# A change to a kernel

A Trainium2 kernel in raw Bass. Each change is traced through the code before it is run; then its result is given, and at the end why.

## The inputs

From the reference program:

~~~python
D_MODEL = 1024
BATCH = 1
SEQ = 512
DEPTH = 2
EPS = 1e-6
ROPE_THETA = 10000.0
NEG = -1e30
TINY = 1e-30
Q_BLOCK = 128
NSA_HEADS = 8
NSA_KV_GROUPS = 2
NSA_HEAD_DIM = 64
CMP_BLOCK = 32
CMP_STRIDE = 16
CMP_HIDDEN = 4 * NSA_HEAD_DIM
SLC_BLOCK = 64
SLC_TOPK = 16
N_LOCAL_FORCED = 2
FORCE_BONUS = 1e4
SLC_Q_BLOCK = 64
WINDOW = 512
MLA_HEADS = 8
MLA_Q_LORA = 256
MLA_KV_LORA = 128
MLA_NOPE = 64
MLA_ROPE = 32
MLA_V = 64
D_FF = 4 * D_MODEL
NSA_Q_COLS = NSA_HEADS * NSA_HEAD_DIM
NSA_KV_COLS = 2 * NSA_KV_GROUPS * NSA_HEAD_DIM
NSA_GATE_COLS = 3 * NSA_HEADS
IN_SPLITS = (NSA_Q_COLS, NSA_KV_COLS, NSA_KV_COLS, NSA_KV_COLS, NSA_GATE_COLS,
             MLA_Q_LORA, MLA_KV_LORA, MLA_ROPE, D_MODEL, D_MODEL)
IN_COLS = sum(IN_SPLITS)
kernel_name = 'hybrid_nsa_mla_gated_block'
_gather_bg = jax.vmap(jax.vmap(lambda t, i: t[i]))
_drawn_inputs = setup_inputs
def setup_inputs(seed: int = 0) -> dict:
    key = jax.random.key(seed)
    ks = jax.random.split(key, 20)
    L = DEPTH
    hd = NSA_HEAD_DIM
    def nrm(k, shape, scale):
        return jax.random.normal(k, shape, jnp.float32) * scale
    def gain(k, shape):
        return 1.0 + nrm(k, shape, 0.02)
    return {
        'x': nrm(ks[0], (BATCH, SEQ, D_MODEL), 1.0),
        'attn_norm': gain(ks[1], (L, D_MODEL)),
        'w_in': nrm(ks[2], (L, D_MODEL, IN_COLS), D_MODEL ** -0.5),
        'cmp_pe': nrm(ks[3], (L, 2, CMP_BLOCK, hd), 0.1),
        'cmp_w1': nrm(ks[4], (L, 2, CMP_BLOCK * hd, CMP_HIDDEN), (CMP_BLOCK * hd) ** -0.5),
        'cmp_w2': nrm(ks[5], (L, 2, CMP_HIDDEN, hd), CMP_HIDDEN ** -0.5),
        'nsa_w_o': nrm(ks[6], (L, NSA_Q_COLS, D_MODEL), NSA_Q_COLS ** -0.5),
        'mla_q_norm': gain(ks[7], (L, MLA_Q_LORA)),
        'mla_kv_norm': gain(ks[8], (L, MLA_KV_LORA)),
        'mla_w_uq': nrm(ks[9], (L, MLA_Q_LORA, MLA_HEADS * (MLA_NOPE + MLA_ROPE)), MLA_Q_LORA ** -0.5),
        'mla_w_ukv': nrm(ks[10], (L, MLA_KV_LORA, MLA_HEADS * (MLA_NOPE + MLA_V)), MLA_KV_LORA ** -0.5),
        'mla_w_o': nrm(ks[11], (L, MLA_HEADS * MLA_V, D_MODEL), (MLA_HEADS * MLA_V) ** -0.5),
        'w_out': nrm(ks[12], (L, D_MODEL, D_MODEL), D_MODEL ** -0.5),
        'mlp_norm': gain(ks[13], (L, D_MODEL)),
        'w_up': nrm(ks[14], (L, D_MODEL, D_FF), D_MODEL ** -0.5),
        'w_down': nrm(ks[15], (L, D_FF, D_MODEL), D_FF ** -0.5),
        'final_norm': gain(ks[16], (D_MODEL,)),
    }
def setup_inputs(seed=0):
    import zlib
    import numpy as np
    out = dict(_drawn_inputs(seed))
    spreads = {}
    factors = {'attn_norm': 8.0,
     'cmp_pe': 2.711,
     'mla_q_norm': 8.0,
     'mla_kv_norm': 8.0,
     'final_norm': 2.846}
    for name, (base, spread) in spreads.items():
        noise = np.random.default_rng([zlib.crc32(name.encode()), seed]).standard_normal(out[name].shape)
        drawn = base * np.exp(spread * noise) if base else spread * noise
        out[name] = jnp.asarray(drawn.astype(out[name].dtype))
    for name, factor in factors.items():
        out[name] = (out[name] * factor).astype(out[name].dtype)
    return out
~~~

## The kernel

This version passes the check below. Parts that the changes do not touch are left out, as marked.

~~~python
from contextlib import ExitStack
import concourse.bass as bass
from concourse import mybir
F32 = mybir.dt.float32
R32 = mybir.dt.float32r
BF16 = mybir.dt.bfloat16
ACT = mybir.ActivationFunctionType
ALU = mybir.AluOpType
AX = mybir.AxisListType
P = 128
L = 2
S = 512
D = 1024
KT = D // P
QT = S // P
HD = 64
HEADS = 8
PAIRS = HEADS // 2
N_CMP = (S - 32) // 16 + 1
NC = 32
EPS = 1e-6
TINY = 1e-30
NSA_SCALE = HD ** -0.5
MLA_SCALE = 96 ** -0.5
NGATE = 2 * KT
PREFIX = [("KC", 0), ("VC", 0), ("KS", 0), ("V", 0), ("KW", 0), ("V", 1), ("Q", 0), ("CQ", 0), ("Q", 1), ("CQ", 1),
          ("W1", 0), ("CQ", 2), ("W1", 1), ("Q", 2), ("W1", 2), ("MISC", 0), ("W1", 3), ("Q", 3), ("W1", 4), ("GATE", 0),
          ("GATE", 1), ("W1", 5), ("W2K", 0), ("GATE", 2), ("W1", 6), ("GATE", 3), ("W1", 7), ("GATE", 4), ("W2V", 0)]
FIRST_GATE, EARLY = 5, 12
DURING = [("GATE", i) for i in range(FIRST_GATE, EARLY)] + [("MLA", 0)] + [("GATE", i) for i in range(EARLY, NGATE)]
LATE = [("MLA", 1), ("MLA", 2), ("WA", 0), ("MLA", 3), ("WA", 1), ("WA", 2), ("WA", 3)]
UNITS = PREFIX + DURING + LATE
UNIT = {item: u for u, item in enumerate(UNITS)}
U_WB = len(UNITS)
U_OUT = U_WB + KT // 2
U_MLP = U_OUT + KT
QUARTERS = 4
U_QUARTER = 2 * KT
NU = U_MLP + QUARTERS * U_QUARTER
SMALL_UNITS = ("W1", "W2K", "W2V")
SMALL = [u for u, item in enumerate(UNITS) if item[0] in SMALL_UNITS]
BIG = [u for u in range(NU) if u not in SMALL]
SN = {u: n for n, u in enumerate(SMALL)}
BN = {u: b for b, u in enumerate(BIG)}
NS, NB = len(SMALL), len(BIG)
BN.update({NU + b: NB + b for b in range(2)})
SMALL_AT = {("CQ", 0): [0], ("CQ", 1): [1], ("CQ", 2): [2], ("Q", 2): [3], ("MISC", 0): [4], ("Q", 3): [5],
            ("GATE", 1): [7], ("GATE", 2): [8], ("GATE", 3): [9]}
def earlier(u):
    if u in SN:
        return SMALL[SN[u] - 2] if SN[u] >= 2 else -1
    return BIG[BN[u] - 2] if BN[u] >= 2 else BN[u] - 2
WUSED0 = 2
NSA_JOBS = [(t, e, br, qt) for t in range(PAIRS) for e in range(2) for br in range(2) for qt in reversed(range(QT))]
MLA_JOBS = [(t, e, 0, qt) for t in range(PAIRS) for e in range(2) for qt in reversed(range(QT))]
JOBS = NSA_JOBS + MLA_JOBS
NJ, NSA_NJ = len(JOBS), len(NSA_JOBS)
NHP = NJ // QT
NHEAD = 2 * HEADS
PT_STEP = 384
PT_LEN = 3 * PT_STEP + S
LAG_SUM, LAG_T, LAG_SPLIT, LAG_PV, LAG_O = 2, 4, 5, 7, 8
STEPS = NJ + LAG_O + 2
LATE_AT = {STEPS - 5: [0, 2], STEPS - 4: [1, 3], STEPS - 3: [4, 5]}
LATE_ROW = {m: j + 1 for m, j in ((2, NJ - 5), (3, NJ - 4), (4, NJ - 3), (5, NJ - 1))}
PROB_ROWS = [0, 1, 2, 3, 6]
PIECES = 4
FIRST_STEPS = [0, 0, 1, 1, 2, 3, 4, 5, 6, 7, 8, 9]
FILL = {i: [] for i in range(STEPS)}
FILL[10].append((("WT", 0), 0))
FILL[12].append((("WT", 1), 0))
for n in range(len(DURING) * PIECES):
    at = FIRST_STEPS[n] if n < 3 * PIECES else 11 + (n - 3 * PIECES) * 4 // 3
    FILL[at].append((DURING[n // PIECES], n % PIECES))
for item, steps in ((("MLA", 1), (65, 66, 67, 71)), (("MLA", 2), (73, 74, 75, 78)), (("WA", 0), (76, 77, 79, 80)),
                    (("MLA", 3), (81, 82, 83, 86)), (("WA", 1), (84, 85, 87, 88)), (("WA", 2), (90, 91, 93, 94)),
                    (("WA", 3), (96, 97, 98, 99))):
    for piece, i in enumerate(steps):
        FILL[i].append((item, piece))
FIRST_STEP = {item: min(i for i in FILL if (item, 0) in FILL[i]) for item in DURING + LATE}
LAST_STEP = {item: max(i for i in FILL if any(item == x for x, _ in FILL[i])) for item in DURING + LATE}
SPLIT_STEP = {}
for u in range(UNIT[DURING[0]] + 1, U_WB + 2):
    SPLIT_STEP[u] = max(FIRST_STEP[UNITS[u - 1]] if u <= U_WB else 0,
                        max([LAST_STEP.get(UNITS[v], -1) + 1 for v in BIG if v < min(u, U_WB) and (u - v) % 2 == 0], default=0))
def tile_of(item, piece):
    name, i = item
    if name == "MLA":
        return [("MQ", i, 0), ("MQ", i, 1), ("MK", i, 0), ("MV", i, 0)][piece]
    if name == "WA":
        return ("A", 2 * i + piece // 2)
    return item
def ends(item, piece):
    return not (item[0] == "GATE" and piece < PIECES - 1 or item[0] == "WA" and piece % 2 == 0)
FIRST_TILES = [("KC", 0), ("VC", 0), ("KS", 0), ("KW", 0), ("Q", 0), ("CQ", 0), ("Q", 1), ("CQ", 1), ("CQ", 2), ("Q", 2),
               ("CM", 0), ("MISC", 0), ("CB", 0), ("CB", 1), ("GT", 0), ("Q", 3), ("HT", 0), ("GATE", 0), ("GATE", 1),
               ("W2K", 0), ("GATE", 2), ("CS", 0), ("GATE", 3), ("CS", 1), ("GATE", 4), ("HT", 1), ("W2V", 0)]
ENDED = [(i, tile_of(*piece)) for i in range(STEPS) for piece in FILL[i] if ends(*piece)]
TILES = FIRST_TILES + [t for _, t in ENDED]
TILE = {t: g for g, t in enumerate(TILES)}
G_OUT = len(TILES)
G_MLP = G_OUT + KT
NG = G_MLP + QUARTERS * U_QUARTER
GFREE0 = KT + 4
EMPTY = {}
for i, t in ENDED:
    EMPTY[t] = max([i + 1] + list(EMPTY.values()))
# ... lines 108 to 112 left out
for n, t in enumerate(shared):
    BANK[t] = (n + 1 + BANK["GATE", FIRST_GATE - 1]) % 2
# ... lines 115 to 150 left out
def build(nc, units, units_n, params, x_in, tables, cf32, cmasks, gates_dram, out):
    ctx = ExitStack()
    with ctx:
# ... lines 154 to 222 left out
        def wslot(u):
            return narrow[:, SN[u] % 2] if u in SN else wsplit[:, BN[u] % 2]
        def staged(u):
            return stage_n[:, SN[u] % 2, :] if u in SN else stage[:, BN[u] % 2, :]
        def split_begins(eng, l, u, f=0):
            if u in SN:
                eng.wait_ge(s_wn[SN[u] % 2], l * (8 * NS) + (SN[u] // 2 + 1) * 16)
            else:
                eng.wait_ge(s_w[BN[u] % 2], l * (8 * NB) + f * (16 * KT) + (BN[u] // 2 + 1) * 16)
            eng.wait_ge(s_wused, l * NU + f * U_QUARTER + (earlier(u) + 1 + WUSED0))
        def split_rounded(eng, l, u, f=0):
            if u in SN:
                eng.wait_ge(s_whin, l * NS + (SN[u] + 1))
            else:
                eng.wait_ge(s_whi, l * NB + f * U_QUARTER + (BN[u] + 1))
        def split_done(eng, l, u, f=0):
            if u in SN:
                eng.wait_ge(s_wlon[SN[u] % 2], l * (NS // 2) + (SN[u] // 2 + 1))
            else:
                eng.wait_ge(s_wlo[BN[u] % 2], l * (NB // 2) + f * KT + (BN[u] // 2 + 1))
# ... lines 243 to 321 left out
        def _(sp):
# ... lines 323 to 333 left out
            with sp.Fori(0, L) as l:
                for u in range(U_MLP):
# ... lines 336 to 339 left out
                    if u in BN:
                        split_done(sp, l, u)
                        load(l * NB + (BN[u] + 2), BN[u] % 2)
# ... lines 343 to 345 left out
                with sp.Fori(0, QUARTERS * KT) as i:
                    for y in range(2):
                        b = BN[U_MLP] + y
# ... lines 349 to 351 left out
                sp.wait_ge(s_fin, m + 1)
                sp.dma_start(out[m], final[m]).then_inc(s_out, 16)
            for slot in range(2):
                sp.wait_ge(s_w[slot], 16 * (L * NB // 2 + 1))
                sp.wait_ge(s_wn[slot], 16 * (L * NS // 2 + 1))
            sp.wait_ge(s_out, 16 * KT)
        @block.gpsimd
        def _(pool):
            pool.dma_start(par_all[:, :], params).then_inc(s_params, 16)
            pool.memset(ones[:, :], 1.0).then_inc(s_init, 1)
            pool.memset(vblk[:, :, :, :].bitcast(F32), 0.0).then_inc(s_init, 1)
            pool.wait_ge(s_x[1], 16)
            pool.dma_start(constf[:, :, :], cf32).then_inc(s_const, 16)
            pool.dma_start(F[:, 4, 0:3 * P].rearrange("p (c n) -> p c n", c=3), cmasks).then_inc(s_const, 16)
            pool.dma_start(rope[:, :, :], tables).then_inc(s_const, 16)
            pool.wait_ge(s_const, 48)
            with pool.Fori(0, L) as l:
                def key_rest(br):
                    pool.wait_ge(s_rhi, l * 6 + (br + 1))
                    for gr in range(2):
                        src = F[64 * gr:64 * gr + 64, 4 + (br + 1) % 2, :]
                        for hf in range(2):
                            ins = pool.tensor_tensor(KN[64 * hf:64 * hf + 64, br, gr, 1, :], src,
                                                     KN[64 * gr:64 * gr + 64, br, gr, 0, :], ALU.subtract)
                    ins.then_inc(s_kl, 1)
                def scale(j):
                    pool.wait_ge(s_rsum, l * (NJ // 2) + (j // 2 + 1))
                    pool.sem_inc(s_stand, 1)
                    t, e, br, qt = JOBS[j]
                    p, col = prob(j, (qt + 1) * P), (1 + br) * HEADS + 2 * t + e
                    pool.tensor_scalar(p, p, rsum[:, j % 8:j % 8 + 1], gt[:, qt, col:col + 1] if j < NSA_NJ else 1.0,
                                       ALU.mult, ALU.mult).then_inc(s_scl, 1)
                def split_lo(u):
                    split_rounded(pool, l, u)
                    pool.tensor_tensor(wslot(u)[:, 1, :], staged(u), wslot(u)[:, 0, :], ALU.subtract)\
                        .then_inc(s_wlo[BN[u] % 2], 1)
                def store_gate(i):
                    pool.wait_ge(s_ty, l * NGATE + (i + 1))
                    pool.sem_inc(s_stand, 1)
                    pool.dma_start(gates_dram[i], Y[:, i % 2, :]).then_inc(s_gst[i % 2], 16)
                def output_rest(n, scaled):
                    half_ = slice(64 * (n % 2), 64 * (n % 2) + 64)
                    pool.wait_ge(s_scl, l * NJ + scaled)
                    pool.wait_ge(s_ofree, l * NHEAD + (n + 1))
                    pool.tensor_tensor(o_place(n, 1), F[half_, 5, :], F[half_, 4, :], ALU.add)\
                        .then_inc(s_olo, 1)
                    pool.wait_ge(s_olo, l * NHEAD + (n + 1))
                def mla_key_rest(p, scaled):
                    pool.wait_ge(s_scl, l * NJ + scaled)
                    u = max(v for v in SPLIT_STEP if SPLIT_STEP[v] <= FIRST_STEP["MLA", p])
                    split_done(pool, l, u)
                    pool.wait_ge(s_mhi, l * NMHI + (MHI["PE", p] + 1))
                    pool.tensor_tensor(MK[64:128, p % 2, :, 1, :], kpe[64:128, :].unsqueeze(1).broadcast_to([64, 2, S]),
                                       MK[64:128, p % 2, :, 0, :], ALU.subtract).then_inc(s_mlo, 1)
                    pool.wait_ge(s_mlo, l * NMLO + (MLO["PE", p] + 1))
                def mla_query_rest(p, e):
                    pool.wait_ge(s_mhi, l * NMHI + (MHI["MQ", p, e] + 1))
                    pool.tensor_tensor(MQ[:, p % 2, e, 1, :], E[:, e, :], MQ[:, p % 2, e, 0, :], ALU.subtract)\
                        .then_inc(s_mlo, 1)
                def load_gate(m):
                    pool.wait_ge(s_gst[m % 2], l * (16 * KT) + 16 * (m // 2 + 1))
                    if m < 2:
                        pool.wait_ge(s_clo, l * 3 + 3)
                    else:
                        pool.wait_ge(s_gfree, l * NG + (TILE["A", m - 2] + 1 + GFREE0))
                    pool.sem_inc(s_stand, 1)
                    pool.dma_start(E[:, 2 + m % 2, :], gates_dram[m]).then_inc(s_ald[m % 2], 16)
                def load_late_gate(m):
                    if m < 2:
                        pool.wait_ge(s_gst[m], (l + 1) * (16 * KT))
                        pool.wait_ge(s_gfree, l * NG + (TILE["A", 6 + m] + 1 + GFREE0))
                    elif m < 6:
                        pool.wait_ge(s_plo, l * NJ + LATE_ROW[m])
                    else:
                        pool.wait_ge(s_mab, l * KT + (m - 5))
                    pool.sem_inc(s_stand, 1)
                    pool.dma_start(late_gate[m % 6], gates_dram[KT + m]).then_inc(s_gld[m % 6], 16)
                split_lo(UNIT["V", 0])
                for br in range(2):
                    key_rest(br)
                pool.wait_ge(s_kl, l * 2 + 2)
                for i in range(FIRST_GATE):
                    store_gate(i)
                for i in range(STEPS):
                    for u in SPLIT_STEP:
                        if SPLIT_STEP[u] == i - 1:
                            split_lo(u)
                    if i % 2 == 0 and 0 <= i - LAG_SUM < NJ:
                        scale(i - LAG_SUM)
                        scale(i - LAG_SUM + 1)
                    j = i - LAG_O - 2
                    if 0 <= j < NJ - 1 and closes(j) is not None:
                        done = [u for u in SPLIT_STEP if SPLIT_STEP[u] < i]
                        if done:
                            split_done(pool, l, max(done))
                        output_rest(closes(j), min((i - LAG_SUM) // 2 * 2 + 2, NJ))
                    for p in range(2):
                        if FIRST_STEP["MLA", p] == i - 1:
                            mla_key_rest(p, (i - LAG_SUM) // 2 * 2 + 2)
                    for m in range(KT):
                        if EMPTY["A", m] == i + 4:
                            load_gate(m)
                    for t in EMPTY_AT[i - 2]:
                        if t[0] == "GATE":
                            store_gate(t[1])
                        if t[0] == "MQ":
                            mla_query_rest(t[1], t[2])
                    for m in LATE_AT.get(i, []):
                        load_late_gate(m)
                for u in range(U_WB + 2, U_OUT + 1):
                    split_lo(u)
                    if u - U_WB - 2 < 2:
                        load_late_gate(6 + u - U_WB - 2)
                with pool.Fori(0, QUARTERS) as f:
                    for m in range(KT):
                        pool.wait_ge(s_gfree, l * NG + f * U_QUARTER + (G_MLP + m + 1 + GFREE0))
                        if m >= 2:
                            pool.wait_ge(s_hlo, l * (QUARTERS * KT) + f * KT + (m - 1))
                        pool.tensor_tensor(F[:, m % 2, :], Y[:, m % 2, :], Y[:, m % 2, :], ALU.mult)\
                            .then_inc(s_hsq, 1)
        @block.scalar
        def _(act):
            def split_hi(l, u, f=0):
                split_begins(act, l, u, f)
                act.activation(wslot(u)[:, 0, :], staged(u), ACT.Copy).then_inc(s_whin if u in SN else s_whi, 1)
            def square(n, m, x_ready, gain):
                act.wait_ge(s_gfree, x_ready)
                if m >= 3:
                    act.wait_ge(s_sqadd, n * KT + (m - 1))
                act.activation(F[:, m % 2 if m > 0 else 2, :], x[:, m, :], ACT.Square).then_inc(s_sq, 1)
                act.activation(xg[:, 0, m, :], x[:, m, :], ACT.Copy, scale=gain).then_inc(s_xhi, 1)
            def root(n):
                act.wait_ge(s_ms, n + 1)
                act.activation(rc[:, 1, :], SB[1][:, 0:QT], ACT.Sqrt, scale=1.0 / D, bias=eps).then_inc(s_rms, 1)
            def spread(n):
                act.wait_ge(s_spread, n + 1)
                act.activation(rs[:, :], SB[0][:, :], ACT.Copy).then_inc(s_rs, 1)
            for i in range(4):
                act.dma_start(x[:, 2 * i:2 * i + 2, :], x_in[:, 2 * i:2 * i + 2, :]).then_inc(s_x[i], 16)
            act.wait_ge(s_eps, 1)
            act.activation(nmx[:, 0:1], eps, ACT.Sqrt)
            split_hi(0, 0)
            act.wait_ge(s_params, 16)
            for m in range(KT):
                act.wait_ge(s_x[m // 2], 16)
                square(0, m, GFREE0 - KT + (m + 1), par_all[:, PR_ATTN + m:PR_ATTN + m + 1])
            with act.Fori(0, L) as l:
                def emptied(t):
                    act.wait_ge(s_gfree, l * NG + (TILE[t] + 1 + GFREE0))
                def swap(r):
                    act.wait_ge(s_cosd, l * 7 + (r + 1))
                    if r >= 2:
                        act.wait_ge(s_roped, l * 7 + (r - 1))
                    for q in range(4):
                        o = q ^ 1
# ... lines 507 to 520 left out
                def v_hi():
                    act.wait_ge(s_rs, l * 2 + 1)
                    act.wait_ge(s_wused, l * NU + (UNIT["V", 1] + 1 + WUSED0))
# ... lines 524 to 528 left out
                def copies(kind):
# ... lines 530 to 532 left out
                    else:
                        emptied(("VC", 0))
# ... lines 535 to 599 left out
                def probs_hi(j):
                    hp, qt = j // QT, JOBS[j][3]
                    act.wait_ge(s_trans, l * NJ + (j + 1))
# ... lines 603 to 605 left out
                def exps(i):
                    w = (JOBS[i][3] + 1) * P
                    act.wait_ge(s_max, l * NJ + (i + 1))
                    act.activation(prob(i, w), score_tile(i), ACT.Exp, bias=nmx[:, i % 4:i % 4 + 1],
                                   accum_out=sums[:, i % 4:i % 4 + 1]).then_inc(s_exp, 1)
                def output_hi(j, n):
# ... lines 612 to 615 left out
                    if n == 6:
                        act.wait_ge(s_wused, l * NU + (UNIT["GATE", NGATE - 1] + 1 + WUSED0))
                    act.activation(F[half_, 4, :], O[n % 2][64:128, :], ACT.Copy)
                    act.activation(o_place(n, 0), O[n % 2][0:64, :], ACT.Copy).then_inc(s_ohi, 1)
                def gate_tanh(i):
                    emptied(("GATE", i))
                    act.activation(Y[:, i % 2, :], Y[:, i % 2, :], ACT.Tanh, scale=0.5).then_inc(s_ty, 1)
                def mla_begin(p):
                    act.wait_ge(s_scores, l * NJ + QK_AFTER[p])
# ... lines 625 to 646 left out
                for u, item in enumerate(PREFIX):
                    name, i = item
                    if u in BN and item != ("GATE", FIRST_GATE - 1):
                        split_hi(l, BIG[BN[u] + 2])
                    if u == 0:
                        spread(l * 2)
                    if name == "VC":
# ... lines 654 to 656 left out
                    if item == ("V", 0):
# ... lines 658 to 661 left out
                    if item == ("V", 1):
# ... lines 663 to 681 left out
                    if item == ("GATE", 0):
# ... lines 683 to 685 left out
                    if item == ("GATE", 2):
# ... lines 687 to 690 left out
                    if name == "GATE":
# ... lines 692 to 695 left out
                for i in range(STEPS):
                    if 0 <= i - LAG_SPLIT < NJ:
# ... lines 698 to 706 left out
                    if i < NJ:
# ... lines 708 to 716 left out
                    for t in EMPTY_AT[i - 1]:
                        if t[0] == "GATE":
# ... lines 719 to 722 left out
                    if 0 <= j < NJ and closes(j) is not None:
# ... lines 724 to 760 left out
        def _(dve):
            chain = Chain(dve, s_dvec)
            def split_lo(l, u, f=0):
                split_rounded(dve, l, u, f)
                dve.tensor_tensor(wslot(u)[:, 1, :], staged(u), wslot(u)[:, 0, :], ALU.subtract)\
                    .then_inc(s_wlon[SN[u] % 2] if u in SN else s_wlo[BN[u] % 2], 1)
# ... lines 767 to 786 left out
            split_lo(0, 0)
# ... lines 788 to 791 left out
            with dve.Fori(0, L) as l:
# ... lines 793 to 944 left out
                def max_of(i):
                    dve.wait_ge(s_scores, l * NJ + (i + 1))
                    if JOBS[i][3] == 0:
                        dve.wait_ge(s_exp, l * NJ + i)
                    dve.tensor_reduce(nmx[:, i % 4:i % 4 + 1], score_tile(i), AX.X, ALU.max, negate=True)\
                        .then_inc(s_max, 1)
                def sums_of(j):
                    dve.wait_ge(s_exp, l * NJ + (j + 2))
                    dve.reciprocal(rsum[:, j % 8:j % 8 + 2], sums[:, j % 4:j % 4 + 2]).then_inc(s_rsum, 1)
                def probs_lo(j):
                    slot, qt = (j // QT) % 2, JOBS[j][3]
                    dve.wait_ge(s_phi, l * NJ + (j + 1))
# ... lines 957 to 962 left out
                        .then_inc(s_ofree, 1)
                    if n == NHEAD - 1:
                        dve.wait_ge(s_ofree, l * NHEAD + NHEAD)
                        dve.wait_ge(s_olo, l * NHEAD + (NHEAD - 1))
                        dve.tensor_tensor(o_place(n, 1), F[half_, 5, :], F[half_, 4, :], ALU.add).then_inc(s_olo, 1)
                def mla_rotate(p, e):
                    if p > 0:
                        dve.wait_ge(s_mlo, l * NMLO + (MLO["MQ", p - 1, e] + 1))
                    dve.wait_ge(s_mready, l * 12 + (3 * p + e + 1))
                    dve.tensor_tensor(E[:, e, :], g_tile(("MQ", p, e))[:, :], tabM, ALU.mult).then_inc(s_gfree, 1)
                def gated_half(m):
                    if m % 2 == 0:
                        dve.wait_ge(s_first, l * 8 + (m // 2 + 1))
                    else:
                        dve.wait_ge(s_wused, l * NU + (UNIT["WA", m // 2] + 1 + WUSED0))
                    dve.wait_ge(s_ald[m % 2], l * 64 + 16 * (m // 2 + 1))
                    if m in (2, 3):
                        dve.wait_ge(s_gst[m % 2], (l + 1) * (16 * KT))
                    if m == 4:
                        own(("GATE", NGATE - 1))
                    if m == 5:
                        dve.wait_ge(s_mlo, l * NMLO + (MLO["PE", 1] + 1))
                    if m >= 6:
                        dve.wait_ge(s_mlo, l * NMLO + (MLO["MQ", 3, m - 6] + 1))
                    dve.scalar_tensor_tensor(half_out[m], E[:, 2 + m % 2, :], 1.0, g_tile(("A", m))[:, :], ALU.add,
                                             ALU.mult).then_inc(s_gfree, 1)
                def mla_k(p):
                    dve.wait_ge(s_mhi, l * NMHI + (MHI["MK", p, 0] + 1))
                    for e in range(2):
                        ins = dve.tensor_tensor(MK[0:64, p % 2, e, 1, :], g_tile(("MK", p, 0))[64 * e:64 * e + 64, :],
                                                MK[0:64, p % 2, e, 0, :], ALU.subtract)
                    ins.then_inc(s_gfree, 1)
                def mla_v(p):
                    dve.wait_ge(s_mhi, l * NMHI + (MHI["MV", p, 0] + 1))
                    src = g_tile(("MV", p, 0))[:, :].rearrange("p (a n) -> p a n", n=HD)
                    both = MV[p % 2][:, :, :, :].rearrange("p t e n -> p (t e) n")
                    dve.tensor_tensor(both[:, :, HD:P], src, both[:, :, 0:HD], ALU.subtract).then_inc(s_gfree, 1)
                def merged_lo(m):
                    dve.wait_ge(s_mghi, l * KT + (m + 1))
                    dve.tensor_tensor(H[:, 1, m, :], F[:, 6 + m % 2, :], H[:, 0, m, :], ALU.subtract).then_inc(s_mglo, 1)
                chain.restart()
                split_lo(l, 1)
                dve.wait_ge(s_xlo, l * 16 + 8)
                dve.tensor_copy(nextgain[:, :], par_all[:, bass.ds(l * NPAR + NPAR, KT)])
                dve.tensor_copy(par[:, 0:PR_QN], par_all[:, bass.ds(l * NPAR, PR_QN)])
                dve.tensor_scalar(par[:, PR_QN:PR_KVN], par_all[:, bass.ds(l * NPAR + PR_QN, 2)], MLA_SCALE, None, ALU.mult)
                dve.tensor_copy(par[:, PR_KVN:NPAR], par_all[:, bass.ds(l * NPAR + PR_KVN, NPAR - PR_KVN)]).then_inc(s_par, 1)
                dve.wait_ge(s_par, l + 1)
                norm_diagonals(l * 2)
                for u, item in enumerate(PREFIX):
                    name, i = item
                    if u == 0:
                        split_lo(l, BIG[2])
                        dve.wait_ge(s_rs, l * 2 + 1)
                        dve.tensor_tensor(cosR, cosN, rs[:, :], ALU.mult)
                        dve.tensor_tensor(sinR, sinN, rs[:, :], ALU.mult).then_inc(s_tab, 1)
                    if item in ROPED:
                        cosines(ROPED.index(item))
                    if name == "VC":
                        evac(item, item, E[:, 0, :])
                    if name == "CQ":
                        if i == 0:
                            dve.wait_ge(s_cc, l * 2 + 2)
                        if i == 1:
                            dve.wait_ge(s_tb, l * 2 + 2)
                        evac(item, item, E[:, i, :])
                    if name == "MISC":
                        evac(item, item, E[:, 5, :])
                        key_products()
                    if item == ("GATE", 0):
                        hidden_lo(0)
                    if item == ("GATE", 2):
                        kc_lo()
                    if name == "GATE":
                        if i >= 2:
                            dve.wait_ge(s_gst[i % 2], l * (16 * KT) + 16 * (i // 2))
                        evac(item, item, Y[:, i % 2, :])
                    if 0 < u and u in BN and item not in (("GATE", FIRST_GATE - 1), ("VC", 0)):
                        split_lo(l, BIG[BN[u] + 2])
                    if name == "VC":
                        blocks(0)
                    if name == "KS":
                        blocks_lo(0)
                    if item == ("V", 0):
                        blocks(1)
                    if name == "KW":
                        blocks_lo(1)
                    if item == ("V", 1):
                        v_lo()
                    if item == ("CQ", 0):
                        q_lo(0)
                    if item == ("CQ", 1):
                        q_lo(1)
                    if item == ("W1", 2):
                        c_diagonals()
                    if name == "MISC":
                        q_lo(2)
                        key_sum()
                        for c in range(3):
                            c_norm(c)
                    if item == ("Q", 3):
                        nsa_gates()
                        hidden_sum(0)
                        hidden(0)
                    if item in ROPED:
                        rotated(ROPED.index(item))
                    if item == ("GATE", 0):
                        split_lo(l, UNIT["W2K", 0])
                        q_lo(3)
                    if item == ("W1", 7):
                        hidden_sum(1)
                        hidden(1)
                    if item in (("GATE", 3), ("GATE", 4)):
                        compressed_max(i - 3)
                    for n in SMALL_AT.get(item, []):
                        split_lo(l, SMALL[n])
                for i in range(STEPS):
                    if i < NJ:
                        max_of(i)
                    if i % 2 == 0 and 0 <= i - LAG_SUM < NJ:
                        sums_of(i - LAG_SUM)
                    if 0 <= i - LAG_SPLIT < NJ:
                        probs_lo(i - LAG_SPLIT)
                    if i == 0:
                        hidden_lo(1)
                    if i == 3:
                        vc_lo()
                    for t in EMPTY_AT[i]:
                        name = t[0]
                        if name == "WT":
                            compressed_lo(t[1])
                        if name == "GATE":
                            dve.wait_ge(s_gst[t[1] % 2], l * (16 * KT) + 16 * (t[1] // 2))
                            evac(t, t, Y[:, t[1] % 2, :])
                        if name == "MQ":
                            mla_rotate(t[1], t[2])
                        if name == "MK":
                            mla_k(t[1])
                        if name == "MV":
                            mla_v(t[1])
                        if name == "A":
                            gated_half(t[1])
                    j = i - LAG_O - 1
                    if 0 <= j < NJ and closes(j) is not None:
                        output_lo(closes(j))
                    if 3 <= i < 9:
                        compressed_weights((i - 3) // 3, (i - 3) % 3)
                    if 11 <= i < 14:
                        c_lo(i - 11)
                for m in range(KT):
                    if m % 2 == 0:
                        dve.wait_ge(s_first, l * 8 + (4 + m // 2 + 1))
                    else:
                        dve.wait_ge(s_wused, l * NU + (U_WB + m // 2 + 1 + WUSED0))
                    late_gate_here(dve, l, m)
# ... lines 1118 to 1121 left out
                    if m == KT - 2:
                        split_lo(l, U_OUT + 1)
# ... lines 1124 to 1127 left out
                for m in range(KT):
# ... lines 1129 to 1131 left out
                    split_lo(l, U_OUT + m + 2)
                    norm_sum(l * 2 + 1, m, par[:, PR_MLP + m:PR_MLP + m + 1])
                def up(f):
                    for m in range(KT):
                        if isinstance(f, int) and m == 0:
                            norm_diagonals(l * 2 + 1)
                            split_lo(l, U_MLP + m + 2, f)
# ... lines 1139 to 1142 left out
                        if not (isinstance(f, int) and m == 0):
                            split_lo(l, U_MLP + m + 2, f)
# ... lines 1145 to 1147 left out
                def down(f, k, splits=True):
                    dve.wait_ge(s_wused, l * NU + f * U_QUARTER + (U_MLP + KT + k + 1 + WUSED0))
                    dve.tensor_tensor(x[:, k, :], x[:, k, :], last_tile(k)[:, :], ALU.add).then_inc(s_gfree, 1)
                    if splits:
                        split_lo(l, U_MLP + KT + k + 2, f)
# ... lines 1153 to 1181 left out
        def _(pe):
# ... lines 1183 to 1205 left out
            with pe.Fori(0, L) as l:
# ... lines 1207 to 1216 left out
                def values_of(hf):
                    u = UNIT["V", hf]
# ... lines 1219 to 1316 left out
                def gate(i, piece):
                    u, dst = UNIT["GATE", i], g_tile(("GATE", i))[:, :]
                    if piece == 0:
                        unit(u)
                        free(("GATE", i))
# ... lines 1322 to 1343 left out
                def gate_ahead(i):
                    project(("GATE", i), (lambda k: compressed_scores(i - 3, k)) if i in (3, 4) else None)
                for item in PREFIX:
                    name, i = item
                    if name == "V":
# ... lines 1349 to 1356 left out
                    elif name == "GATE":
# ... lines 1358 to 1363 left out
                    elif name == "VC":
# ... lines 1365 to 1374 left out
                    if item == ("GATE", 0):
# ... lines 1376 to 1389 left out
                def scores(i):
# ... lines 1391 to 1393 left out
                    if i % QT == 0 and i > 0:
                        pe.wait_ge(s_exp, l * NJ + (i - 2))
                    elif i >= 2:
                        pe.wait_ge(s_exp, l * NJ + (i - 1))
                    if i >= NSA_NJ and qt == QT - 1:
                        pe.wait_ge(s_mlo, l * NMLO + (MLO["MQ", t, e] + 1))
                        emptied(("MK", t, 0))
                    products(i, True)
                    if qt > 1:
                        pe.matmul(score_tile(i)[:, qt * P:qt * P + P], identb, causal, start=False, stop=True,
                                  skip_group_check=True).then_inc(s_scores, 1)
                    else:
                        products(i + 1, False)
                        bank = SB[(3 * (i // QT) + 2) % 2]
                        pe.matmul(bank[:, P:3 * P], identb, causal.unsqueeze(1).broadcast_to([P, 2, P]), start=False,
                                  stop=True, skip_group_check=True).then_inc(s_scores, 2)
                def turn(j):
                    pe.wait_ge(s_scl, l * NJ + (j + 1))
                    if j >= 2:
                        pe.wait_ge(s_plo, l * NJ + (j - 1))
                    else:
                        pe.wait_ge(s_gfree, l * NG + (LAST_T[j] + 1 + GFREE0))
                    for kt in range(JOBS[j][3] + 1):
                        ins = pe.transpose(TP[j % 2][:, kt * P:(kt + 1) * P], prob(j, S)[:, kt * P:(kt + 1) * P], ident)
                    ins.then_inc(s_trans, 1)
                def values(j):
                    t, e, br, kt = JOBS[j]
                    nsa, slot = j < NSA_NJ, (j // QT) % 2
                    n = (0 if nsa else HEADS) + 2 * t + e
                    dst = O[n % 2]
                    opens = kt == QT - 1 and br == 0
                    pe.wait_ge(s_plo, l * NJ + (j + 1))
                    if opens and n == 1:
                        emptied(("WT", 1))
                    if opens and n >= 2:
                        pe.wait_ge(s_ofree, l * NHEAD + (n - 1))
                    if opens and not nsa and e == 0:
                        emptied(("MV", t, 0))
                    if nsa and br == 1 and kt == 0:
                        gr, b = t // 2, 2 * (t % 2) + e
                        emptied(("WT", gr))
                        for c in range(2):
                            pe.matmul(dst[:, :], vblk[:, gr, b, :], pcT[:, gr, c, :], start=False, stop=False,
                                      skip_group_check=True)
                    v = VN[:, kt, br, t // 2, :] if nsa else MV[t % 2][:, kt, e, :]
                    for c in range(2):
                        ins = pe.matmul(dst[:, kt * P:S], v, PT[:, slot, c, kt * S:(kt + 1) * S - kt * P],
                                        start=opens and c == 0, stop=closes(j) is not None and c == 1,
                                        skip_group_check=True)
                    if kt == 0:
                        ins.then_inc(s_pv, 1)
                def nsa_half(i, piece):
                    u, m = UNIT["WA", i], 2 * i + piece // 2
                    if piece == 0:
                        unit(u)
                        pe.wait_ge(s_olo, l * NHEAD + HEADS)
                    if piece % 2 == 0:
                        free(("A", m))
                    for k in (2 * (piece % 2), 2 * (piece % 2) + 1):
                        ins = three(g_tile(("A", m))[:, :], wtile(u, 4 * (m % 2) + k), rows(on if k < 3 else xg, k),
                                    k == 0, k == 3)
                    if piece % 2 == 1:
                        ins.then_inc(s_first if m % 2 == 0 else s_wused, 1)
                def between(item, piece):
                    name, i = item
                    if name == "GATE":
                        gate(i, piece)
                    elif name == "MLA":
                        mla(i, piece)
                    elif name == "WA":
                        nsa_half(i, piece)
                    else:
                        weights_T(i)
                pe.wait_ge(s_vlo, l + 1)
                pe.wait_ge(s_kl, l * 2 + 2)
                pe.wait_ge(s_rlo, l * 4 + 4)
                for i in range(STEPS):
                    if i < NJ:
                        scores(i)
                    if i == 0:
                        hidden_T(1)
                    if i == 2:
                        compressed_values()
                    for piece in FILL[i]:
                        between(*piece)
                    if 0 <= i - LAG_PV < NJ:
                        values(i - LAG_PV)
                    if 0 <= i - LAG_T < NJ:
                        turn(i - LAG_T)
                def mla_half(m, ks):
                    for k in ks:
                        ins = three(b_tile(m)[:, :], wtile(U_WB + m // 2, 4 * (m % 2) + k), rows(xg, 4 + k), k == 0, k == 3)
                    if k == 3:
                        ins.then_inc(s_first if m % 2 == 0 else s_wused, 1)
                pe.wait_ge(s_olo, l * NHEAD + (NHEAD - 2))
                unit(U_WB)
                for m in range(2):
                    mla_half(m, range(3))
                unit(U_WB + 1)
                mla_half(2, range(3))
                pe.wait_ge(s_olo, l * NHEAD + NHEAD)
                for m in range(2):
                    mla_half(m, (3,))
                mla_half(2, (3,))
                mla_half(3, range(4))
                for m in range(4, KT):
                    if m % 2 == 0:
                        unit(U_WB + m // 2)
                    if m >= 4:
                        pe.wait_ge(s_mab, l * KT + (m - 3))
                    mla_half(m, range(4))
                def out_tile(m, ks):
                    for k in ks:
                        if m == 0:
                            pe.wait_ge(s_mglo, l * KT + (k + 1))
                        ins = three(last_tile(m)[:, :], wtile(U_OUT + m, k), rows(H, k), k == 0, k == KT - 1)
                    if k == KT - 1:
                        ins.then_inc(s_wused, 1)
                def out_ready(m):
                    unit(U_OUT + m)
                    pe.wait_ge(s_gfree, l * NG + (BEFORE[G_OUT + m] + 1 + GFREE0))
                out_ready(0)
                out_tile(0, range(KT - 2))
                out_ready(1)
                out_tile(1, range(KT // 2))
                out_tile(0, range(KT - 2, KT))
                out_tile(1, range(KT // 2, KT))
                for m in range(2, KT):
                    out_ready(m)
                    out_tile(m, range(KT))
                def up(f):
                    for m in range(KT):
                        u = U_MLP + m
                        split_done(pe, l, u, f)
                        pe.wait_ge(s_gfree, l * NG + f * U_QUARTER + (G_MLP + m + 1 + GFREE0 - 4))
                        before = None
                        if isinstance(f, int) and m == 0:
                            before = lambda k: pe.wait_ge(s_xlo, l * 16 + (8 + k + 1))
                        if isinstance(f, int) and m == 1:
                            before = lambda k: spread(l * 2 + 1) if k == 5 else None
                        tile(last_tile(m)[:, :], u, xg, before)
                        if isinstance(f, int) and m == 0:
                            mean_square(l * 2 + 1)
                def down(f):
                    for m in range(KT):
                        u = U_MLP + KT + m
                        split_done(pe, l, u, f)
                        pe.wait_ge(s_gfree, l * NG + f * U_QUARTER + (G_MLP + KT + m + 1 + GFREE0 - 4))
                        tile(last_tile(m)[:, :], u, H,
                             (lambda k: pe.wait_ge(s_hlo, l * (QUARTERS * KT) + f * KT + (k + 1))) if m == 0 else None)
                up(0)
                with pe.Fori(0, QUARTERS - 1) as f:
                    down(f)
                    up(f + 1)
                down(QUARTERS - 1)
            mean_square(L * 2)
            for half in range(2):
                cols = slice(256 * half, 256 * half + 256)
                pe.wait_ge(s_diag, L * 2 + (half + 1))
                if half == 1:
                    pe.wait_ge(s_rms, L * 2 + 1)
                pe.matmul(SB[half][:, cols], ones[:, :], F[:, 3, cols], start=True, stop=True).then_inc(s_spread, 1)
def _columns(w, cols):
    import numpy as np
    w = w[:, cols]
    return np.ascontiguousarray(w.reshape(-1, P, w.shape[1]).transpose(1, 0, 2)).reshape(P, -1)
def _units(w):
# ... lines 1561 to 1564 left out
    for l in range(L):
        wi, w1, w2 = w["w_in"][l], w["cmp_w1"][l], w["cmp_w2"][l]
        def put(u, slab):
            dst = narrow[l * NS + SN[u]] if u in SN else slabs[l * NB + BN[u]]
# ... lines 1569 to 1574 left out
        put(UNIT["V", 0], v[:, 0:1024])
        put(UNIT["V", 1], v[:, 1024:2048])
        put(UNIT["KC", 0], _columns(wi, r(512, 640)))
        put(UNIT["VC", 0], _columns(wi, r(640, 768)))
# ... lines 1579 to 1582 left out
        for i in range(2 * KT):
            put(UNIT["GATE", i], _columns(wi, r(1720 + 128 * i, 1848 + 128 * i)))
# ... lines 1585 to 1652 left out
~~~

## The check

Each version is built for the chip and then run in the instruction-level simulator with its race detector on. The run must end, and the outputs must be finite and agree with the reference within bounds. A version can fail by a data race, a semaphore race, a deadlock, NaN or inf, wrong values, a read of memory that it has not written, or a refusal by the build. The simulator fills memory that was never written with NaN and refuses most reads of bytes that still belong to an earlier tile.

## Change 1, to the kernel above

~~~diff
--- before.py
+++ after.py
@@ -26,7 +26,7 @@
 PREFIX = [("KC", 0), ("VC", 0), ("KS", 0), ("V", 0), ("KW", 0), ("V", 1), ("Q", 0), ("CQ", 0), ("Q", 1), ("CQ", 1),
           ("W1", 0), ("CQ", 2), ("W1", 1), ("Q", 2), ("W1", 2), ("MISC", 0), ("W1", 3), ("Q", 3), ("W1", 4), ("GATE", 0),
           ("GATE", 1), ("W1", 5), ("W2K", 0), ("GATE", 2), ("W1", 6), ("GATE", 3), ("W1", 7), ("GATE", 4), ("W2V", 0)]
-FIRST_GATE, EARLY = 5, 12
+FIRST_GATE, EARLY = 4, 12
 DURING = [("GATE", i) for i in range(FIRST_GATE, EARLY)] + [("MLA", 0)] + [("GATE", i) for i in range(EARLY, NGATE)]
 LATE = [("MLA", 1), ("MLA", 2), ("WA", 0), ("MLA", 3), ("WA", 1), ("WA", 2), ("WA", 3)]
 UNITS = PREFIX + DURING + LATE
~~~

### Trace

1. One hunk: `FIRST_GATE, EARLY = 4, 12`, formerly 5.
   - `DURING` gains ("GATE", 4) in front.
   - This feeds `UNITS`, `UNIT`, `BIG`, `BN`, `NB`, `NU`, `FILL`, `TILES`, `TILE`, `SPLIT_STEP` and the bank choice `BANK["GATE", FIRST_GATE - 1]`.
   - It moves the skip `item != ("GATE", FIRST_GATE - 1)` on ACT and DVE, and shortens `store_gate` on Pool to i = 0..3.
   - `PREFIX` and `FIRST_TILES` are untouched.

2. Unit numbers. `PREFIX` has 29 entries; ("GATE", 3) is u=25, ("GATE", 4) is u=27 and ("W2V", 0) is u=28. `DURING` now begins with ("GATE", 4) at u=29, so that item appears twice. `UNIT = {item: u ...}` keeps the last, so `UNIT["GATE", 4]` = 29. `U_WB` goes from 48 to 49, `NU` from 124 to 125. With `NS` = 10, `NB` goes from 114 to 115.

3. Big indices. Before u=25 stand eight small units (seven W1 and W2K), so BN[25]=17. Before u=27 stand nine, so BN[27]=18. Unit 28 is small, so BN[29]=19 and BN[30]=20.

4. Does the fill overflow? `len(DURING) * PIECES` is 52, and n=51 gives 11 + 39*4//3 = 63, while `STEPS` is 106. It fits.

5. Who splits BN 19, the weights in unit 29? In the prefix each big item splits `BIG[BN[u] + 2]`. The first trip, u=0, splits BN 2. A middle trip, ("GATE", 2) at u=23, has BN 16 and splits BN 18. ("GATE", 3), BN 17, should split BN 19, but both ACT and DVE now skip it. ("GATE", 4), BN 18, is no longer skipped and asks for BN 20. Pool's `SPLIT_STEP` begins at `UNIT[DURING[0]] + 1` = 30, which is BN 20 again. The printed calls thus leave BN 19 out and name BN 20 twice.

6. What does PE require at the prefix's GATE 4? `gate_ahead(4)` calls `project(("GATE", 4), ...)`. The body of `project` is left out, but it is given the item and no unit number, and the printed `gate` looks up `UNIT["GATE", i]`. By that lookup the unit is 29. `split_done` for it waits `s_wlo[1]` >= 19//2 + 1 = 10. Odd splits BN 1, 3, ..., 17 give 9 increments. The tenth would have to come from BN 19 or a later odd unit.

7. Can another engine supply it? ACT at ("GATE", 4) runs `split_hi(l, BIG[20])`. `split_begins` waits `s_wused` >= earlier(30) + 1 + 2 = 27 + 3 = 30. That needs PE to have used unit 27, the very item at which PE is waiting. DVE's low half of BN 20 waits `s_whi` >= 21, while ACT has rounded only BN 0..18, a count of 19. DVE also puts `evac` of GATE 4 in front of it. Pool's later `split_lo(30)` and `split_lo(31)` wait 21 and 22 on the same semaphore. None can advance.

8. Could loads release it? SP loads BN 19 after BN 17 is split, and BN 20 after BN 18. The data arrives, but a load increments `s_w`, not `s_wlo`. The cycle stays.

9. Does the tile side close it independently? `TILES` also lists ("GATE", 4) twice, and `TILE` keeps the later position. ACT's `emptied(("GATE", 4))`, if reached in the prefix, would wait for evacuations counted through that later tile. The bodies around it are left out; this only adds a second suspicion.

10. Layer parity. `NB` = 115 is odd: the next layer's BN 0 is loaded as index 115 by the item with BN 113, into slot 1, while layer 1 reads unit 0 from `BN[0] % 2` = 0. The slab layout would also write GATE 4 to index 19 through `UNIT`, leaving 18 without it. The parity fault could damage values, but needs execution beyond the prefix of layer 0.

11. Ranking. The missing split of BN 19 is met in layer 0 on every schedule: PE waits for the tenth `s_wlo[1]`, ACT waits for PE's use of unit 27, and DVE and Pool wait behind them. The parity fault comes later. The omitted bank and `BEFORE` tables could in principle object earlier, but nothing printed shows that. The forecast is a deadlock.

Verdict before the run: it deadlocks (chance of passing: 2 in 100).

### Result

The version deadlocked.

~~~text
DeadlockException: Deadlock detected!
simulate(): machine quiescent with 8 timeline(s) still parked — deadlock:
  Core 0: ACT waits for PE, PE waits for PL, PL waits for ACT.
  The program has branches, so an instruction said to be still to come may never run.
  Core 0: ACT is stuck at I-2039 (Activation, kernel.py:476): s_wused (Sem117) is 29 and must be >= 30. PE I-5876 (Matmult, kernel.py:1186) adds 1 on each pass of its loop, and PE is stuck in that loop at I-6623; 92 more instructions would add to it.
  Core 0: PE is stuck at I-6623 (RegisterAlu, just before kernel.py:1285): s_wlo1 (Sem116) is 9 and must be >= 10. PL I-698 (TensorTensor, kernel.py:386) adds 1 on each pass of its loop, and PL is stuck in that loop at I-745; 40 more instructions would add to it.
  Core 0: PL is stuck at I-745 (TensorTensor, kernel.py:386): s_whi (Sem111) is 19 and must be >= 21. ACT I-1704 (Activation, kernel.py:476) adds 1 on each pass of its loop, and ACT is stuck in that loop at I-2039; 82 more instructions would add to it.
  Core 0: DVE is stuck at I-4108 (TensorTensor, kernel.py:795): s_wused (Sem117) is 29 and must be >= 32. PE I-5876 (Matmult, kernel.py:1186) adds 1 on each pass of its loop, and PE is stuck in that loop at I-6623; 92 more instructions would add to it.
  Core 0: SP is stuck at I-10210 (FusedRegOps, just before kernel.py:324): s_wlo1 (Sem116) is 9 and must be >= 10. PL I-698 (TensorTensor, kernel.py:386) adds 1 on each pass of
~~~

## Trying a fix

Steps 5 to 7 found this: PE's s_wlo1 at 9 needs 10, ACT's s_wused at 29 needs 30, PL's s_whi at 19 needs 21. ("GATE", 4) must have one unit and one tile, without losing its compressed work. DVE's 32 and the cut SP line follow.

~~~diff
--- before.py
+++ after.py
@@ -26,9 +26,9 @@
 PREFIX = [("KC", 0), ("VC", 0), ("KS", 0), ("V", 0), ("KW", 0), ("V", 1), ("Q", 0), ("CQ", 0), ("Q", 1), ("CQ", 1),
           ("W1", 0), ("CQ", 2), ("W1", 1), ("Q", 2), ("W1", 2), ("MISC", 0), ("W1", 3), ("Q", 3), ("W1", 4), ("GATE", 0),
-          ("GATE", 1), ("W1", 5), ("W2K", 0), ("GATE", 2), ("W1", 6), ("GATE", 3), ("W1", 7), ("GATE", 4), ("W2V", 0)]
+          ("GATE", 1), ("W1", 5), ("W2K", 0), ("GATE", 2), ("W1", 6), ("GATE", 3), ("W1", 7), ("W2V", 0), ("GATE", 4)]
 FIRST_GATE, EARLY = 4, 12
 DURING = [("GATE", i) for i in range(FIRST_GATE, EARLY)] + [("MLA", 0)] + [("GATE", i) for i in range(EARLY, NGATE)]
 LATE = [("MLA", 1), ("MLA", 2), ("WA", 0), ("MLA", 3), ("WA", 1), ("WA", 2), ("WA", 3)]
-UNITS = PREFIX + DURING + LATE
+UNITS = PREFIX + DURING[1:] + LATE
 UNIT = {item: u for u, item in enumerate(UNITS)}
 U_WB = len(UNITS)
@@ -95,5 +95,5 @@
 FIRST_TILES = [("KC", 0), ("VC", 0), ("KS", 0), ("KW", 0), ("Q", 0), ("CQ", 0), ("Q", 1), ("CQ", 1), ("CQ", 2), ("Q", 2),
                ("CM", 0), ("MISC", 0), ("CB", 0), ("CB", 1), ("GT", 0), ("Q", 3), ("HT", 0), ("GATE", 0), ("GATE", 1),
-               ("W2K", 0), ("GATE", 2), ("CS", 0), ("GATE", 3), ("CS", 1), ("GATE", 4), ("HT", 1), ("W2V", 0)]
+               ("W2K", 0), ("GATE", 2), ("CS", 0), ("GATE", 3), ("CS", 1), ("HT", 1), ("W2V", 0)]
 ENDED = [(i, tile_of(*piece)) for i in range(STEPS) for piece in FILL[i] if ends(*piece)]
 TILES = FIRST_TILES + [t for _, t in ENDED]
@@ -604,5 +604,7 @@
                         act.wait_ge(s_pv, l * NHP + (hp - 1))
                     act.activation(pt_view(hp % 2, 0, qt), tp_view(j % 2, qt), ACT.Copy).then_inc(s_phi, 1)
+                stepping = []
                 def exps(i):
+                    stepping.append(i)
                     w = (JOBS[i][3] + 1) * P
                     act.wait_ge(s_max, l * NJ + (i + 1))
@@ -619,4 +621,6 @@
                     act.activation(o_place(n, 0), O[n % 2][0:64, :], ACT.Copy).then_inc(s_ohi, 1)
                 def gate_tanh(i):
+                    if i == FIRST_GATE and not stepping:
+                        return
                     emptied(("GATE", i))
                     act.activation(Y[:, i % 2, :], Y[:, i % 2, :], ACT.Tanh, scale=0.5).then_inc(s_ty, 1)
@@ -647,5 +651,5 @@
                 for u, item in enumerate(PREFIX):
                     name, i = item
-                    if u in BN and item != ("GATE", FIRST_GATE - 1):
+                    if u in BN and item not in (("GATE", FIRST_GATE - 1), ("GATE", FIRST_GATE)):
                         split_hi(l, BIG[BN[u] + 2])
                     if u == 0:
@@ -1034,9 +1038,9 @@
                     if item == ("GATE", 2):
                         kc_lo()
-                    if name == "GATE":
+                    if name == "GATE" and i < FIRST_GATE:
                         if i >= 2:
                             dve.wait_ge(s_gst[i % 2], l * (16 * KT) + 16 * (i // 2))
                         evac(item, item, Y[:, i % 2, :])
-                    if 0 < u and u in BN and item not in (("GATE", FIRST_GATE - 1), ("VC", 0)):
+                    if 0 < u and u in BN and item not in (("GATE", FIRST_GATE - 1), ("GATE", FIRST_GATE), ("VC", 0)):
                         split_lo(l, BIG[BN[u] + 2])
                     if name == "VC":
@@ -1343,4 +1347,8 @@
                         ins.then_inc(s_wused, 1)
                 def gate_ahead(i):
+                    if i == FIRST_GATE:
+                        for k in range(KT):
+                            compressed_scores(i - 3, k)
+                        return
                     project(("GATE", i), (lambda k: compressed_scores(i - 3, k)) if i in (3, 4) else None)
                 for item in PREFIX:
~~~

One unit 28 and one tile for ("GATE", 4) restore NB to 114. Pool's splits start at unit 29, BN 19, exactly where the prefix stops. The prefix entry keeps only compressed scores and maximum; the projection, evacuation and tanh run in the steps. The left-out PE and ACT branches likely call gate_ahead and gate_tanh, and the bank table likely tolerates the shorter FIRST_TILES; those guesses, and later gate steps up to 63, carry the risk. Chance of passing: 42 in 100.

The patched version failed with a data race.

~~~text
RaceCondition: Serialization hazard (Pool instruction with Q7 core 4 reading SBUF partitions 64-79 then Pool instruction with Q7 core 0 reading SBUF partitions 64-79): the earlier instruction is Pool instruction #86 and engine Pool is only synchronized with Pool instructions through #85 when the current instruction issues; two Q7 cores both reading, or both writing, the same 16 SBUF partitions at the same time can corrupt data and hang the Pool engine (seen on trn2 hardware). Make the Pool engine wait for the earlier instruction's completion before it issues the current one.
Earlier instruction:
I-1017 :  PL TensorTensor wait:S[s_mhi]>=R[Pool_tmp_1014] out=[dt.float32r@area_set+512:[[10240, 128], [1, 512]]] in=[dt.float32@E_set:[[3072, 128], [1, 512]], dt.float32r@area_set:[[10240, 128], [1, 512]]] op=AluOpType.subtract  update:S[s_mlo]++1
Current instruction:
[cut]
~~~

### A second try, on top of the first

The first deadlock is gone, and a fault it hid now shows. The message's earlier instruction is PL's E minus MQ, in mla_query_rest; its E offset 0 means e = 0. With the longer DURING, ("MLA", 0) piece 0 lands at step 11 + 20 * 4 // 3 = 37, so EMPTY is 38 and Pool subtracts at step 40, formerly 35. The current instruction is cut. Likely it is output_rest(3) at step 41: JOBS 31 closes head 3 if closes, left out, marks each head's last job, and its slice starts at partition 64. It waits for older splits, then `s_scl` at 40, met before the subtraction, and then s_ofree. No scale falls in step 41. The query must complete first. Waiting on its own s_mlo inside mla_query_rest, as mla_key_rest does, serves every following Pool instruction and all eight queries.

~~~diff
--- before.py
+++ after.py
@@ -409,4 +409,5 @@
                     pool.tensor_tensor(MQ[:, p % 2, e, 1, :], E[:, e, :], MQ[:, p % 2, e, 0, :], ALU.subtract)\
                         .then_inc(s_mlo, 1)
+                    pool.wait_ge(s_mlo, l * NMLO + (MLO["MQ", p, e] + 1))
                 def load_gate(m):
                     pool.wait_ge(s_gst[m % 2], l * (16 * KT) + 16 * (m // 2 + 1))
~~~

Pool now waits for the full-width subtraction itself, using the count PE already awaits for these queries, so no later operand starting at partition 64 can overlap it. The wait needs only a Pool instruction already issued, so it should not deadlock if MLO follows program order, as its other uses suggest. Remaining risk: later steps, up to gate 15 at 63, and left-out waits tuned to the old FILL may hide another race. Chance of passing: 66 in 100.

The patched version passed the check.

The passing version differs from the one that raced by the new wait alone, so the two runs bear out that wait. No run tested the hunks of the first patch apart, and the patched version was not run on a chip. ("GATE", 4) is projected in the steps, as the change intended, so the faults are cured. The overlap of its projection with `compressed_scores(1, k)` is given up. The new wait follows all eight queries, though one hazard was reported, so it may order more than needed. The `gate_ahead` and `gate_tanh` edits guessed at left-out callers, and the shorter `FIRST_TILES` at the left-out bank table.

## Why change 1 failed

The code gives the first rule: each half of every big unit must be made by exactly one split, and every item needs one place in `UNITS`. With 5 the two lists were disjoint, and the prefix's last split met the first of Pool's range. With 4 the prefix skipped the split of BN 19, while the repeated item kept Pool's range starting at BN 20. A chip would hang too, since the Trainium skill, in "Debugging Trainium Hangs", names unsatisfiable semaphore waits as a cause.

The second rule comes from the race message: two Pool instructions whose operands start at different partitions may put two Q7 cores on the same 16 partitions; if both read or both write them, the earlier must complete first. Before the change the query at step 35 was followed by scales up to step 40. By the printed lines, `output_rest(3)` waited for their `s_scl`, and so also for the query issued before them. The later step took that cover away. That `output_rest(3)` is the current instruction is inferred from the order of the printed Pool code, since the message is cut there and the body of `closes` is left out. The message reports this hazard as seen on trn2 hardware.

The trace in hindsight. Steps 5 to 7 decided it. Step 5 is false in "In the prefix each big item splits": DVE excepts ("VC", 0), index 1, and Pool's `split_lo(UNIT["V", 0])` does index 3, so the nine odd increments still stand. Step 6 rested on the left-out body of `project`; the deadlock message settles the lookup at unit 29. Step 9 rested on left-out lines and stays open. The odd `NB` and slab placement of step 10 had no reported effect before the deadlock; the patched version has neither, with `NB` = 114 and one unit for ("GATE", 4). Step 4 checked that the later `FILL` fits, but no step asked which waits of Pool relied on its old steps, and there the second fault lay.

To carry over. When a constant moves the boundary between two work lists joined into one numbered table, check that no item appears in both, and recount which engine splits each unit on either side of the boundary. Then recheck waits that held only because of the step at which other work happened to fall.
